# A change to a kernel

A Trainium2 kernel in Tile for eight cores. Each change is traced through the code before it is run; then its result is given, and at the end why.

## The inputs

From the reference program:

~~~python
D_MODEL = 1024
BATCH = 1
SEQ = 2048
DEPTH = 2
PLE_DIM = 256
RET_HEADS = 4
RET_HEAD_DIM = 128
SB_HEADS = 4
SB_HEAD_DIM = 128
RET_WIDTH = RET_HEADS * RET_HEAD_DIM
SB_WIDTH = SB_HEADS * SB_HEAD_DIM
EVEN_WIDTH = RET_WIDTH + SB_WIDTH
EVEN_PROJ = 4 * RET_WIDTH + 4 * SB_WIDTH
RET_CHUNK = 128
SB_BLOCK = 128
ROPE_BASE = 10000.0
RWKV_HEAD_DIM = 64
RWKV_HEADS = D_MODEL // RWKV_HEAD_DIM
DECAY_LORA = 64
ICLR_LORA = 64
VRES_LORA = 32
N_EVEN = (DEPTH + 1) // 2
N_ODD = DEPTH // 2
N_VRES = max(N_ODD - 1, 0)
RMS_EPS = 1e-6
GN_EPS = 1e-5
LNX_EPS = 64e-5
kernel_name = "hybrid_retention_stickbreak_rwkv7_ple"
_drawn_inputs = setup_float32
def setup_float32(seed: int = 0) -> dict:
    key = jax.random.key(0)
    ks = jax.random.split(key, 32)
    nrm = lambda kk, shape, s: jax.random.normal(kk, shape, jnp.float32) * s
    uni = lambda kk, shape: jax.random.uniform(kk, shape, jnp.float32)
    D = D_MODEL
    return {
        "x": nrm(ks[0], (BATCH, SEQ, D), 1.0),
        "p": nrm(ks[1], (DEPTH, BATCH, SEQ, PLE_DIM), 1.0),
        "norm_gain": 1.0 + nrm(ks[2], (DEPTH, D), 0.1),
        "final_gain": 1.0 + nrm(ks[3], (D,), 0.1),
        "ple_proj": nrm(ks[4], (DEPTH, PLE_DIM, D), PLE_DIM ** -0.5),
        "ple_gate": nrm(ks[5], (DEPTH, D, D), D ** -0.5),
        "even_w_in": nrm(ks[6], (N_EVEN, D, EVEN_PROJ), D ** -0.5),
        "even_w_out": nrm(ks[7], (N_EVEN, EVEN_WIDTH, D), EVEN_WIDTH ** -0.5),
        "ret_gn_gain": 1.0 + nrm(ks[8], (N_EVEN, RET_WIDTH), 0.1),
        "odd_mu": uni(ks[9], (N_ODD, 6, D)),
        "odd_w_in": nrm(ks[10], (N_ODD, 4, D, D), D ** -0.5),
        "odd_w_out": nrm(ks[11], (N_ODD, D, D), D ** -0.5),
        "rwkv_w0": -6.0 + 5.0 * uni(ks[12], (N_ODD, D)),
        "rwkv_w1": nrm(ks[13], (N_ODD, D, DECAY_LORA), D ** -0.5),
        "rwkv_w2": nrm(ks[14], (N_ODD, DECAY_LORA, D), 0.1 * DECAY_LORA ** -0.5),
        "rwkv_a0": nrm(ks[15], (N_ODD, D), 0.1),
        "rwkv_a1": nrm(ks[16], (N_ODD, D, ICLR_LORA), D ** -0.5),
        "rwkv_a2": nrm(ks[17], (N_ODD, ICLR_LORA, D), 0.1 * ICLR_LORA ** -0.5),
        "rwkv_v0": 1.0 + nrm(ks[18], (N_VRES, D), 0.1),
        "rwkv_v1": nrm(ks[19], (N_VRES, D, VRES_LORA), D ** -0.5),
        "rwkv_v2": nrm(ks[20], (N_VRES, VRES_LORA, D), 0.1 * VRES_LORA ** -0.5),
        "rwkv_k_k": 0.85 + nrm(ks[21], (N_ODD, D), 0.1),
        "rwkv_k_a": 1.0 + nrm(ks[22], (N_ODD, D), 0.1),
        "rwkv_r_k": nrm(ks[23], (N_ODD, RWKV_HEADS, RWKV_HEAD_DIM), 0.1),
        "rwkv_lnx_gain": 1.0 + nrm(ks[24], (N_ODD, D), 0.1),
        "rwkv_lnx_bias": nrm(ks[25], (N_ODD, D), 0.02),
    }
def setup_float32(seed=0):
    import zlib
    import numpy as np
    out = dict(_drawn_inputs(seed))
    spreads = {}
    factors = {'rwkv_w1': 8.0,
     'rwkv_w2': 8.0,
     'rwkv_a0': 3.966,
     'rwkv_a1': 3.974,
     'rwkv_a2': 4.009,
     'rwkv_lnx_bias': 8.0}
    for name, (base, spread) in spreads.items():
        noise = np.random.default_rng([zlib.crc32(name.encode()), seed]).standard_normal(out[name].shape)
        drawn = base * np.exp(spread * noise) if base else spread * noise
        out[name] = __import__('jax').numpy.asarray(drawn.astype(out[name].dtype))
    for name, factor in factors.items():
        out[name] = (out[name] * factor).astype(out[name].dtype)
    return out
def setup_inputs():
    return {k: jnp.asarray(v).astype(jnp.bfloat16) for k, v in setup_float32(0).items()}
~~~

## The kernel

This version passes the check below. Parts that the changes do not touch are left out, as marked.

~~~python
import numpy as np
import concourse.bass as bass
from concourse import mybir
from contextlib import ExitStack
from concourse.libnrt import PhysicalAddress, get_dma_mask_from_physical, logical_to_physical_core_id
BF = mybir.dt.bfloat16
F32 = mybir.dt.float32
AF = mybir.ActivationFunctionType
OP = mybir.AluOpType
PSUM = bass.MemoryType.PSUM
G8 = [list(range(8))]
def input_shard_spec():
    return {
        "ret_gn_gain": (None, ("core_a", "core_b")),
        "rwkv_lnx_gain": (None, ("core_a", "core_b", "hbm")),
    }
def _core_consts():
    out = np.zeros((8, 128, 900), np.float64)
    half = 64
    inv = (np.float32(10000.0) ** (-np.arange(half, dtype=np.float32) / np.float32(half))).astype(np.float32)
    ar = np.arange(128)
    for c in range(8):
# ... lines 23 to 46 left out
def _shared_consts():
    P = 128
# ... lines 49 to 71 left out
    def lvl(b):
        return ((tt // (2 * b) == ss // (2 * b)) & ((tt // b) % 2 == 1) & ((ss // b) % 2 == 0)).astype(float)
# ... lines 74 to 78 left out
def kernel(tc, ins, outs):
    nc = tc.nc
    V, A, Pl, T = nc.vector, nc.scalar, nc.gpsimd, nc.tensor
# ... lines 82 to 85 left out
    es = ExitStack()
    def flat(ap, s):
        return ap.rearrange(s)
    with es:
# ... lines 90 to 92 left out
        def open_pool(stack, name, bufs=1):
            return stack.enter_context(tc.tile_pool(name=name, bufs=bufs, reuse_waits="tile"))
# ... lines 95 to 102 left out
        sc = cst.tile([128, 1664], BF, name="sc")
        nc.scalar.dma_start(out=sc[:, 0:128], in_=sc_dram[:, 0:128])
        vr0 = act.tile([2, 1024], BF, name="vr0")
        nc.scalar.dma_start(out=vr0[:], in_=ins["norm_gain"][:, :])
        xn = act.tile([128, 3, 1024], BF, name="xn", tag="xn")
# ... lines 108 to 113 left out
        vr = act.tile([16, 1024], BF, name="vr")
        V.memset(vr[:], 0.0)
        Pl.dma_start(out=vr[2:8, :], in_=ins["odd_mu"][0, :, :])
        for r, nm in ((8, "rwkv_w0"), (9, "rwkv_a0"), (10, "rwkv_k_k"), (11, "rwkv_k_a"), (13, "rwkv_lnx_bias")):
            Pl.dma_start(out=vr[r:r + 1, :], in_=ins[nm][:, :])
        Pl.dma_start(out=vr[12:13, :], in_=ins["rwkv_r_k"][:, :, :].rearrange("a h n -> a (h n)"))
        Pl.dma_start(out=vr[14:15, 0:128], in_=ins["ret_gn_gain"][:, :])
        nc.scalar.dma_start(out=vr[15:16, 0:128], in_=ins["rwkv_lnx_gain"][:, :])
        def load_w(src, tag, n, bufs, eng, pool=None):
            t = (pool or wp).tile([128, 8, n], BF, name=tag, tag=tag, bufs=bufs)
            eng.dma_start(out=t[:], in_=src.rearrange("(k p) f -> p k f", p=128))
            return t
        win = ins["even_w_in"]
        W = {}
        cc = cst.tile([128, 1028], F32, name="cc")
        pn = act.tile([128, 2, 2, 256], BF, name="pn")
        pnh = act.tile([1, 256], BF, name="pnh")
        def load0(q):
            W[q] = load_w(win[0, :, 512 * q:512 * q + 512], "wb", 512, 6, nc.sync)
# ... lines 133 to 140 left out
        def load_ple(l):
            t = wp.tile([128, 2, 1024], BF, name=f"wple{l}", tag=f"wple{l}")
            nc.sync.dma_start(out=t[:], in_=ins["ple_proj"][l].rearrange("(k p) f -> p k f", p=128))
            wple.append(t)
# ... lines 145 to 152 left out
        maskB = sc[:, 1024:1152]
        I64 = sc[:, 1152:1216]
        nm1 = sc[:, 1216:1280]
        sg1T = sc[:, 1280:1344]
        sgl = [sc[:, 1344 + 64 * k:1408 + 64 * k] for k in range(5)]
        epsr = cst.tile([128, 4], F32, name="epsr")
# ... lines 159 to 163 left out
        p2 = pl0.enter_context(tc.tile_pool(name="p2", bufs=3, space=PSUM))
        p1 = pl0.enter_context(tc.tile_pool(name="p1", bufs=2, space=PSUM))
        def ps2(dt=F32):
            return p2.tile([128, 1024 if dt == F32 else 2048], dt, name="ps2", tag="ps2")
        def ps1(dt=F32):
            return p1.tile([128, 512 if dt == F32 else 1024], dt, name="ps1", tag="ps1")
        ss0 = cst.tile([128, 4], F32, name="ss0x")
        V.memset(ss0[:], 1024.0)
        sqx = act.tile([128, 3, 1024], BF, name="sqx", tag="sB")
# ... lines 173 to 180 left out
        vt0 = cst.tile([128, 8, 2], F32, name="vt0")
# ... lines 182 to 185 left out
        hn = a0.tile([128, 8, 258], BF, name="hn", tag="hn")
# ... lines 187 to 197 left out
        def halo_hn():
            V.tensor_tensor(hn[:, :, 256:257], ph[:, 0:8].unsqueeze(2), vt0[:, :, 0:1], op=OP.mult)
        xT = a0.tile([128, 8, 258], BF, name="xT")
        def raw_xT():
            pt = ps2(BF)
            ptv = pt[:].rearrange("p (k t) -> p k t", k=8)
            for k in range(8):
                for t in range(2):
                    T.transpose(ptv[:, k, 128 * t:128 * t + 128], xn[:, t, 128 * k:128 * k + 128], ident)
            A.copy(xT[:, :, 0:256], ptv)
            ph = ps1()
            for k in range(8):
                T.matmul(ph[:, k:k + 1], lhsT=xn[0:1, 2, 128 * k:128 * k + 128], rhs=sc[0:1, 0:1], start=True, stop=True)
            V.tensor_copy(xT[:, :, 256:257], ph[:, 0:8].unsqueeze(2))
        vt = cst.tile([128, 8, 16], F32, name="vt")
        def make_vt():
            pv = ps1(BF)
            for k in range(8):
                T.transpose(pv[:, 16 * k:16 * k + 16], vr[:, 128 * k:128 * k + 128], sc[0:16, 0:16])
            V.tensor_copy(vt[:], pv[:, 0:128].rearrange("p (k v) -> p k v", k=8))
        sA = act.tile([128, 8, 896], BF, name="sA", tag="sA")
        rA = a0.tile([128, 8, 896], BF, name="rA", tag="rA")
        sB = act.tile([128, 8, 640], BF, name="sB", tag="sB")
        rB = a0.tile([128, 8, 640], BF, name="rB", tag="rB")
        def exchange(dst, src):
            with tc.collective(replica_groups=G8, shared_outs=[dst[:]], sems=1) as c:
                (r,) = c.sems
                n = c.remote_dma_broadcast_einops(dst[:], src[:], remote_sem=r, rearrange="R p S f -> S p R f")
                c.wait_inc(r, n, acquire=[dst[:]])
        def nat(q):
            ps = ps2()
            for t in range(2):
                for k in range(8):
                    T.matmul(ps[:, 512 * t:512 * t + 512], lhsT=hn[:, k, 128 * t:128 * t + 128], rhs=W[q][:, k, :], start=(k == 0), stop=(k == 7))
            return ps
        def rope(ps, name):
            o = act.tile([128, 2, 4, 128], BF, name=name, tag="qk")
            t1 = act.tile([128, 2, 4, 128], BF, name="t1", tag="t1")
            t2 = act.tile([128, 2, 4, 128], BF, name="t2", tag="t2")
# ... lines 237 to 246 left out
        def head_tr(src):
            ps = ps1(BF)
            for h in range(4):
                for t in range(2):
                    T.transpose(ps[:, 256 * h + 128 * t:256 * h + 128 * t + 128], src[:, t, h, :], ident)
            return ps
        def dup(buf, o, n):
            bv = buf[:].rearrange("p (h d) f -> p h d f", d=2)
            V.tensor_copy(bv[:, :, 1, o:o + n], bv[:, :, 0, o:o + n])
        def d0(buf, o, n):
            return buf[:].rearrange("p (h d) f -> p h d f", d=2)[:, :, 0, o:o + n]
# ... lines 258 to 273 left out
        def projT(q, w, evac):
            ps = ps2()
            for h in range(4):
                for k in range(8):
                    T.matmul(ps[:, 256 * h:256 * h + 256], lhsT=W[q][:, k, 128 * h:128 * h + 128], rhs=hn[:, k, 0:256], start=(k == 0), stop=(k == 7))
            return ps
# ... lines 280 to 288 left out
        fence = cst.tile([1, 8], BF, name="fence")
# ... lines 290 to 296 left out
        sg0 = a0.tile([128, 8, 258], BF, name="sg0", tag="sg0")
        def gate0(qi, hh):
            q = (3, 7)[qi]
            ps = ps2()
            psv = ps[:].rearrange("p (a f) -> p a f", a=2)
            for a in range(2):
                h = 2 * hh + a
                for k in range(8):
                    T.matmul(psv[:, a, 0:257], lhsT=W[q][:, k, 128 * h:128 * h + 128], rhs=hn[:, k, 0:257], start=(k == 0), stop=(k == 7))
            f = 4 * qi + 2 * hh
            A.activation(sg0[:, f:f + 2, 0:257], psv[:, :, 0:257], AF.Sigmoid)
            V.tensor_tensor(sg0[:, f:f + 2, 0:257], psv[:, :, 0:257], sg0[:, f:f + 2, 0:257], op=OP.mult)
# ... lines 309 to 314 left out
        pT = act0.tile([128, 2, 2, 258], BF, name="pT")
# ... lines 316 to 326 left out
        sR = a0.tile([128, 8, 130], BF, name="sR")
        rR = a0.tile([128, 8, 130], BF, name="rR")
        sS = a0.tile([128, 8, 130], BF, name="sS")
        rS = a0.tile([128, 8, 130], BF, name="rS")
        V.memset(sR[:], 0.0)
        mneg = act.tile([128, 256], BF, name="mneg")
        V.tensor_copy(mneg[:], cc[:, 640:896])
        V.memset(sS[:], 0.0)
        kd = act.tile([128, 8, 2, 128], BF, name="kd")
        for t in range(2):
            V.tensor_scalar(kd[:, :, t, :], rA[:, :, 384 + 128 * t:512 + 128 * t], cc[:, 896 + t:897 + t], None, op0=OP.mult)
        sm = act.tile([128, 8, 2, 128], BF, name="sm", tag="sm")
# ... lines 339 to 350 left out
        Sf = act.tile([128, 7, 128], F32, name="Sf")
# ... lines 352 to 357 left out
        Sb = act.tile([128, 7, 128], BF, name="Sb")
        A.copy(Sb[:], Sf[:])
        qd = act.tile([128, 8, 128], BF, name="qd", tag="qd")
# ... lines 361 to 370 left out
        zero = act.tile([128, 512], BF, name="zero")
# ... lines 372 to 375 left out
        R = [[act.tile([128, 512], BF, name=f"R{h}{v}") for v in range(2)] for h in range(2)]
# ... lines 377 to 382 left out
        def dims(k):
            J, hf = tasks[k]
            i0 = max(J, 4 * hf)
            return J, hf, i0, 4 * hf + 4, (4 * hf + 4 - i0) * 128, (i0 - 4 * hf) * 128
        def s_z(k):
            J, hf, i0, i1, n, c0 = dims(k)
            z = ps2()
            zv = z[:].rearrange("p (b q) -> p b q", b=2)
            for b in (1, 0):
                T.matmul(zv[:, b, 0:n], lhsT=rB[:, J, 128 + 128 * b:256 + 128 * b], rhs=rB[:, i0:i1, 0:128], start=True, stop=False, skip_group_check=True)
                if i0 == J:
                    T.matmul(zv[:, b, 0:128], lhsT=ident, rhs=mneg[:, 128 * b:128 * b + 128], start=False, stop=False, skip_group_check=True)
            st[k] = [zv, None, None, None]
        def s_min(k):
            n = dims(k)[4]
            e1 = sb.tile([128, 2, 512], F32, name="e1", tag="e1")
            V.tensor_scalar(e1[:, :, 0:n], st[k][0][:, :, 0:n], 40.0, None, op0=OP.min)
            st[k][1] = e1
        def s_ln(k):
            n = dims(k)[4]
            e1 = st[k][1]
            A.activation(e1[:, :, 0:n], e1[:, :, 0:n], AF.Exp)
            A.activation(e1[:, :, 0:n], e1[:, :, 0:n], AF.Ln, bias=1.0)
        def s_max(k):
            n = dims(k)[4]
            sp = sb.tile([128, 2, 512], BF, name="sp", tag="sp", bufs=3)
            V.tensor_tensor(sp[:, :, 0:n], st[k][1][:, :, 0:n], st[k][0][:, :, 0:n], op=OP.max)
            st[k][2] = sp
        def s_mm2(k):
            J, hf, i0, i1, n, c0 = dims(k)
            zv, sp = st[k][0], st[k][2]
            for b in (1, 0):
                T.matmul(zv[:, b, 0:n], lhsT=nL, rhs=sp[:, b, 0:n], start=False, stop=False, skip_group_check=True)
                if b == 0:
                    T.matmul(zv[:, b, 0:n], lhsT=nones, rhs=sp[:, 1, 0:n], start=False, stop=False, skip_group_check=True)
            for b in (1, 0):
                T.matmul(zv[:, b, 0:n], lhsT=nones, rhs=R[hf][ver[hf]][:, c0:c0 + n], start=False, stop=True, skip_group_check=True)
        def s_R(k):
            J, hf, i0, i1, n, c0 = dims(k)
            sp = st[k][2]
            if J > 0:
                old, new = R[hf][ver[hf]], R[hf][1 - ver[hf]]
                V.tensor_tensor(new[:, c0:c0 + n], old[:, c0:c0 + n], sp[:, 1, 0:n], op=OP.add)
                V.tensor_tensor(new[:, c0:c0 + n], new[:, c0:c0 + n], sp[:, 0, 0:n], op=OP.add)
                ver[hf] = 1 - ver[hf]
        def s_w(k):
            n = dims(k)[4]
            w = sb.tile([128, 2, 512], BF, name="w", tag="w")
            A.activation(w[:, :, 0:n], st[k][0][:, :, 0:n], AF.Exp)
            st[k][3] = w
        def s_av(k):
            J, hf, i0, i1, n, c0 = dims(k)
            w = st[k][3]
            for b in (1, 0):
                T.matmul(oacc[hf][:, c0:c0 + n], lhsT=rB[:, J, 384 + 128 * b:512 + 128 * b], rhs=w[:, b, 0:n], start=False, stop=(J == 0 and b == 0), skip_group_check=True)
            del st[k]
        W1 = {}
        owin = ins["odd_w_in"]
        def load1(q, hf):
            W1[q, hf] = load_w(owin[0, q, :, 512 * hf:512 * hf + 512], "wb", 512, 6, nc.sync)
        lw1 = wp.tile([128, 8, 128], BF, name="lw1")
        nc.sync.dma_start(out=lw1[:, :, 0:64], in_=ins["rwkv_w1"][0].rearrange("(k p) f -> p k f", p=128))
        nc.sync.dma_start(out=lw1[:, :, 64:128], in_=ins["rwkv_a1"][0].rearrange("(k p) f -> p k f", p=128))
        lw2 = wp.tile([64, 2, 1024], BF, name="lw2")
# ... lines 447 to 450 left out
        o16 = act.tile([128, 1024], BF, name="o16", tag="o16")
# ... lines 452 to 458 left out
        od = act.tile([128, 1024], BF, name="od")
        V.tensor_tensor(od[:], o16[:], pm[:], op=OP.subtract)
        osq = act.tile([128, 1024], BF, name="osq", tag="o16")
# ... lines 462 to 468 left out
        orl = act.tile([128, 1024], F32, name="orl", tag="sm")
        A.activation(orl[:], pvv[:], AF.Ln, bias=epsr[:, 0:1])
        orr = act.tile([128, 1024], BF, name="orr", tag="qd")
        A.activation(orr[:], orl[:], AF.Exp, scale=-0.5)
        NT = len(tasks)
# ... lines 474 to 498 left out
        mx = act.tile([128, 8, 258], BF, name="mx", tag="mx")
        def mix(kind, r2):
            rv2 = r2[:].rearrange("p (h q) f -> p h q f", q=2)
            for pp in range(2):
                V.tensor_tensor(mx[:, 4 * kind:4 * kind + 4, 128 * pp:128 * pp + 128], rv2[:, :, pp, 0:128], sg0[:, 4 * kind:4 * kind + 4, 128 * pp:128 * pp + 128], op=OP.mult)
            V.tensor_tensor(mx[:, 4 * kind:4 * kind + 4, 256:257], rv2[:, :, 1, 128:129], sg0[:, 4 * kind:4 * kind + 4, 256:257], op=OP.mult)
        h1p = act.tile([128, 8, 258], F32, name="h1p", tag="h1p")
        h1b = act.tile([128, 8, 258], BF, name="h1b", tag="h1b")
        ple = act.tile([128, 8, 258], BF, name="ple", tag="ple")
        def pairT(w, rhs, ks, wd, f):
            ps = ps2()
            psv = ps[:].rearrange("p (a f) -> p a f", a=2)
            for a in range(2):
                for n, k in enumerate(ks):
                    T.matmul(psv[:, a, 0:wd], lhsT=w[:, k, 128 * (f + a):128 * (f + a) + 128], rhs=rhs(k), start=(n == 0), stop=(n == len(ks) - 1))
            return psv
# ... lines 515 to 526 left out
        fgb = cst.tile([128, 1024], BF, name="fgb")
# ... lines 528 to 531 left out
        sgg = act.tile([128, 8, 258], BF, name="sgg", tag="sgg")
        h2 = act0.tile([128, 8, 258], BF, name="h2", tag="h2")
        sq1 = act.tile([128, 8, 258], BF, name="sq", tag="sq")
        hn1 = act0.tile([128, 8, 258], BF, name="hn1", tag="hn1")
# ... lines 536 to 546 left out
        ms = act0.tile([128, 260], F32, name="ms", tag="ms")
        A.preload_act_table_set("natural_log_exp_and_others")
        A.activation(ms[:, 0:257], pss[:, 0:257], AF.Ln, scale=1.0 / 1024, bias=epsr[:, 3:4])
        rstd = act0.tile([128, 260], BF, name="rstd", tag="rstd")
# ... lines 551 to 560 left out
        xx = act.tile([128, 8, 256], BF, name="xx")
        V.tensor_tensor(xx[:, :, 1:256], hn1[:, :, 0:255], hn1[:, :, 1:256], op=OP.subtract)
        V.tensor_tensor(xx[:, :, 0:1], hn1[:, :, 256:257], hn1[:, :, 0:1], op=OP.subtract)
        def lerp_scale(pi, on_act):
            xs = act.tile([128, 8, 256], BF, name="xs", tag="xs", bufs=2)
            for k in range(8):
                if on_act:
                    A.mul(xs[:, k, :], xx[:, k, :], vt[:, k, 2 + pi:3 + pi])
                else:
                    V.tensor_scalar(xs[:, k, :], xx[:, k, :], vt[:, k, 2 + pi:3 + pi], None, op0=OP.mult)
            return xs
        def lerp_add(xs):
            V.tensor_tensor(xs[:], xs[:], hn1[:, :, 0:256], op=OP.add)
            return xs
        def lerp(pi):
            return lerp_add(lerp_scale(pi, False))
        big = {}
        def buf(nm, dt=BF, tag=None, pool=None):
            t = (pool or act).tile([128, 8, 256], dt, name=nm, tag=tag or nm)
            big[nm] = t
            return t
# ... lines 582 to 585 left out
        def proj1(xs, q):
            r = []
            for hf in range(2):
                ps = ps2()
                for a in range(4):
                    for k in range(8):
                        T.matmul(ps[:, 256 * a:256 * a + 256], lhsT=W1[q, hf][:, k, 128 * a:128 * a + 128], rhs=xs[:, k, :], start=(k == 0), stop=(k == 7))
                yield hf, ps
        def lora_up(i, src, dst):
            for f in range(0, 8, 4):
                ps = ps2()
                for a in range(4):
                    T.matmul(ps[:, 256 * a:256 * a + 256], lhsT=lw2[:, i, 128 * (f + a):128 * (f + a) + 128], rhs=src[:], start=True, stop=True)
                for a in range(4):
                    A.activation(dst[:, f + a, :], ps[:, 256 * a:256 * a + 256], AF.Sigmoid, bias=vt[:, f + a, 8 + i:9 + i])
        omka = cst.tile([128, 8], F32, name="omka")
        V.tensor_scalar(omka[:], vt[:, :, 11], -1.0, 1.0, op0=OP.mult, op1=OP.add)
        ple1 = act0.tile([128, 2, 1032], BF, name="ple1")
# ... lines 604 to 609 left out
        rsm = act.tile([128, 2048], BF, name="rsm", tag="ksm")
# ... lines 611 to 617 left out
        tw = act.tile([64, 256], BF, name="tw")
# ... lines 619 to 627 left out
        ta = act.tile([64, 256], BF, name="ta")
# ... lines 629 to 638 left out
        sC = act.tile([128, 8, 1296], BF, name="sC")
        rC = a1s.tile([128, 8, 1296], BF, name="rC")
        scf = act.tile([128, 8, 8], F32, name="scf")
# ... lines 642 to 646 left out
        f1 = act.tile([128, 3, 8, 256], BF, name="f1", tag="f1")
# ... lines 648 to 661 left out
        V.tensor_tensor(ksq, kkT, kkT, op=OP.mult)
        pbs = []
        for hf in range(2):
# ... lines 665 to 667 left out
            ksm = act.tile([128, 1024], F32, name="ksm", tag="ksm", bufs=1)
# ... lines 669 to 678 left out
        vT = act.tile([128, 8, 512], BF, name="vT", tag="F1")[:, :, 0:256]
        for hf, ps in proj1(xv, 2):
            A.copy(hv(vT, hf), p4(ps))
        V.tensor_tensor(kkT, kkT, rkn, op=OP.mult)
# ... lines 683 to 687 left out
        xg = act.tile([128, 8, 256], BF, name="xs", tag="xs", bufs=2)
# ... lines 689 to 726 left out
        act = a1s
        pl1 = ExitStack()
        p2 = pl1.enter_context(tc.tile_pool(name="q2", bufs=3, space=PSUM))
        p1 = pl1.enter_context(tc.tile_pool(name="q1", bufs=2, space=PSUM))
        l1c = ExitStack()
        sc2 = open_pool(l1c, "sc2", 3)
        rcf = act.tile([128, 8, 8], F32, name="rcf")
        V.tensor_tensor(rcf[:], rC[:, :, 1280:1288], rC[:, :, 1288:1296], op=OP.add)
        dcy = act.tile([128, 33], F32, name="dcy")
        grf = act.tile([128, 33], F32, name="grf")
        V.memset(grf[:], 0.0)
        V.tensor_copy(grf[:, 0:32].rearrange("p (r n) -> p r n", r=8), rcf[:, :, 4:8])
        V.tensor_tensor(dcy[:, 0:32].rearrange("p (r n) -> p r n", r=8), rcf[:, :, 0:4], grf[:, 1:33].rearrange("p (r n) -> p r n", r=8), op=OP.add)
        A.activation(dcy[:, 0:32], dcy[:, 0:32], AF.Exp, scale=-cdec)
        s4 = wm.tile([128, 8, 256], BF, name="s4")
        r4 = wm.tile([128, 8, 256], BF, name="r4")
        Sst = act.tile([128, 33, 64], BF, name="Sst")
        V.memset(Sst[:, 0, :], 0.0)
        def mk(nm, w, dt=BF, bufs=4):
            return sc2.tile([128, w], dt, name=nm, tag=nm, bufs=bufs)
        b8 = lambda m, w: m.unsqueeze(1).broadcast_to([128, 8, w])
        hj = lambda h, j: 4 * h + j
        q8 = lambda t: t[:].rearrange("p (q t) -> p q t", q=8)
        cj = lambda t: t[:].rearrange("p (c j f) -> p c j f", c=2, j=4)
        qs = [(h, j, c) for j in range(4) for h in range(2) for c in range(2)]
        def group(g):
            def rv(h, j, off, lo, n):
                return rC[64 * h:64 * h + 64, 2 * g + j // 2, off + 128 * (j % 2) + lo:off + 128 * (j % 2) + lo + n]
            def vn(c, j, h):
                o = 1024 + 128 * (j % 2) + 64 * h
                return rC[64 * c:64 * c + 64, 2 * g + j // 2, o:o + 64]
            def kr2(h, j, c):
                o = 128 * (j % 2) + 64 * c
                return rC[64 * h:64 * h + 64, 2 * g + j // 2, 0:512].rearrange("p (a t) -> p a t", a=2)[:, :, o:o + 64]
# ... lines 761 to 764 left out
            AM = mk("AM", 1024)
            AMv = AM[:].rearrange("p (q a t) -> p q a t", q=8, a=2)
            V.tensor_tensor(AM[:].rearrange("p (q f) -> p q f", q=8), psA[:].rearrange("p (q f) -> p q f", q=8), b8(maskA, 128), op=OP.mult)
            IAT = mk("IAT", 512)
            V.tensor_tensor(q8(IAT), AMv[:, :, 0, :], b8(I64, 64), op=OP.add)
            yield 0.5, 1.5, 0
            psC = ps2()
            for (h, j, c) in qs:
                o = 512 * h + 64 * j
                T.matmul(psC[64 * c:64 * c + 64, o:o + 64], lhsT=rv(h, j, 0, 64 * c, 64), rhs=rv(h, j, 512, 64 * c, 64), start=True, stop=True)
            TX = mk("TX", 1024, bufs=5)
            TXv = TX[:].rearrange("p (a q t) -> p a q t", a=2, q=8)
            t0 = mk("Xs", 512)
            V.tensor_tensor(t0[:].rearrange("p (h j t) -> p h j t", h=2, j=4), psC[:].rearrange("p (h j t) -> p h j t", h=2, j=8)[:, :, 0:4, :], nm1.unsqueeze(1).unsqueeze(1).broadcast_to([128, 2, 4, 64]), op=OP.mult)
            V.tensor_tensor(TXv[:, 0], q8(t0), b8(I64, 64), op=OP.add)
            V.tensor_tensor(TXv[:, 1], q8(IAT), b8(sg1T, 64), op=OP.mult)
            yield 0.3, 1.3, 0
            for li in range(5):
                px = ps1()
                for (h, j, c) in qs:
                    q = hj(h, j)
                    T.matmul(px[64 * c:64 * c + 64, 64 * q:64 * q + 64], lhsT=IAT[64 * c:64 * c + 64, 64 * q:64 * q + 64], rhs=TX[64 * c:64 * c + 64, 64 * q:64 * q + 64], start=True, stop=True)
                Xs = mk("Xs", 512)
                V.tensor_tensor(q8(Xs), q8(px), b8(sgl[li], 64), op=OP.mult)
                yield 0.45, 0.65, 0
                if li == 1:
                    psB = ps2()
                    for (h, j, c) in qs:
                        o = 512 * h + 128 * j
                        T.matmul(psB[64 * c:64 * c + 64, o:o + 128].rearrange("p (a t) -> p a t", a=2), lhsT=rv(h, j, 768, 64 * c, 64), rhs=kr2(h, j, c), start=True, stop=True)
                if li == 0:
                    ptr = ps2(BF)
                    for ti, off in enumerate((0, 512, 768)):
# ... lines 798 to 801 left out
                pt2 = ps2()
                for (h, j, c) in qs:
                    q = hj(h, j)
                    rr = slice(64 * c, 64 * c + 64)
                    if li < 4:
                        T.matmul(pt2[rr, 64 * q:64 * q + 64], lhsT=TX[rr, 512 + 64 * q:576 + 64 * q], rhs=Xs[rr, 64 * q:64 * q + 64], start=True, stop=True)
                    T.matmul(pt2[rr, 512 + 64 * q:576 + 64 * q], lhsT=Xs[rr, 64 * q:64 * q + 64], rhs=TX[rr, 512 + 64 * q:576 + 64 * q], start=True, stop=True)
                TX = mk("TX", 1024, bufs=5)
                if li < 4:
                    A.copy(TX[:], pt2[:])
                else:
                    A.copy(TX[:, 512:1024], pt2[:, 512:1024])
                if li == 1:
                    BR = mk("WU", 1024)
                    A.copy(BR[:], psB[:])
                    BM = mk("BM", 1024)
                    Pl.tensor_tensor(BM[:].rearrange("p (q f) -> p q f", q=8), BR[:].rearrange("p (q f) -> p q f", q=8), b8(maskB, 128), op=OP.mult)
                    yield 1.4, 0, 1.9
                elif li == 0:
                    RHS = mk("RHS", 1024)
# ... lines 822 to 825 left out
                    A.mul(nb[:], ptr[:, 512:1024], -1.0)
                    A.copy(kn[:], ptr[:, 1024:1536])
                    yield 2.2, 0, 2.7
                else:
                    yield 0.9, 0, 0.95
            pz = ps1()
            for (h, j, c) in qs:
                q = hj(h, j)
                rr = slice(64 * c, 64 * c + 64)
                T.matmul(pz[rr, 64 * q:64 * q + 64], lhsT=BM[rr, 128 * q:128 * q + 64], rhs=vn(c, j, h), start=True, stop=True)
            A.copy(RHS[:].rearrange("p (q a f) -> p q a f", q=8, a=2)[:, :, 1, :], q8(pz))
            yield 0.45, 0, 0.55
            pw2 = ps2()
            for (h, j, c) in qs:
                q = hj(h, j)
                rr = slice(64 * c, 64 * c + 64)
                T.matmul(pw2[rr, 128 * q:128 * q + 128], lhsT=TX[rr, 512 + 64 * q:576 + 64 * q], rhs=RHS[rr, 128 * q:128 * q + 128], start=True, stop=True)
            WU = mk("WU", 1024)
            A.copy(WU[:], pw2[:])
            yield 0.9, 0, 0.95
            pp = ps2()
            pq2 = ps2()
            rr = lambda c: slice(64 * c, 64 * c + 64)
            for (h, j, c) in qs:
                q = hj(h, j)
                T.matmul(pp[rr(h), 512 * c + 64 * j:512 * c + 64 * j + 64], lhsT=WU[rr(c), 128 * q:128 * q + 64], rhs=nb[rr(c), 128 * j + 64 * h:128 * j + 64 * h + 64], start=True, stop=True)
            for (h, j, c) in qs:
                q = hj(h, j)
                T.matmul(pp[rr(h), 512 * c + 256 + 64 * j:512 * c + 64 * j + 320], lhsT=WU[rr(c), 128 * q:128 * q + 64], rhs=AM[rr(c), 128 * q + 64:128 * q + 128], start=True, stop=True)
            for (h, j, c) in qs:
                q = hj(h, j)
                o = 512 * c + 64 * j
                T.matmul(pq2[rr(h), o:o + 64], lhsT=kn[rr(c), 128 * j + 64 * h:128 * j + 64 * h + 64], rhs=vn(c, j, h), start=True, stop=False)
                T.matmul(pq2[rr(h), o:o + 64], lhsT=nb[rr(c), 128 * j + 64 * h:128 * j + 64 * h + 64], rhs=WU[rr(c), 128 * q + 64:128 * q + 128], start=False, stop=True)
            for (h, j, c) in qs:
                q = hj(h, j)
                o = 512 * c + 256 + 64 * j
                T.matmul(pq2[rr(h), o:o + 64], lhsT=vn(c, j, h), rhs=BM[rr(c), 128 * q + 64:128 * q + 128], start=True, stop=False)
                T.matmul(pq2[rr(h), o:o + 64], lhsT=WU[rr(c), 128 * q + 64:128 * q + 128], rhs=AM[rr(c), 128 * q + 64:128 * q + 128], start=False, stop=True)
            PT = mk("PT", 512, bufs=4)
            pqv = pq2[:].rearrange("p (c a j f) -> p c a j f", c=2, a=2, j=4)
            YI = mk("YI", 512, bufs=4)
            A.copy(cj(YI), pqv[:, :, 1])
            ppv = pp[:].rearrange("p (c a j f) -> p c a j f", c=2, a=2, j=4)
            V.tensor_tensor(cj(PT), ppv[:, :, 0], I64.unsqueeze(1).unsqueeze(1).broadcast_to([128, 2, 4, 64]), op=OP.add)
            R2 = mk("R2", 512, bufs=4)
            rtv = rC[:, 2 * g:2 * g + 2, 256:512].rearrange("p r (j c f) -> p r j c f", j=2, c=2)
            QD = mk("QD", 512)
            dv = dcy[:, 8 * g:8 * g + 8].rearrange("p (j c) -> p c j", c=2).unsqueeze(3).broadcast_to([128, 2, 4, 64])
            V.tensor_tensor(cj(QD), pqv[:, :, 0], dv, op=OP.mult)
            for c in range(2):
                V.tensor_tensor(cj(R2)[:, c].rearrange("p (r j) f -> p r j f", r=2), ppv[:, c, 1].rearrange("p (r j) f -> p r j f", r=2), rtv[:, :, :, c, :], op=OP.add)
            passed.add(g)
            yield 2.2, 2.0, 0.6
            while chained[0] < g:
                yield None
            for j in range(4):
                for c in range(2):
# ... lines 884 to 886 left out
                    for h in range(2):
                        T.matmul(pcn[rr(h), o:o + 64], lhsT=cj(PT)[rr(h), c, j, :], rhs=Sst[rr(h), n, :], start=True, stop=True)
                    V.scalar_tensor_tensor(Sst[:, n + 1, :], pcn[:, o:o + 64], dcy[:, n:n + 1], cj(QD)[:, c, j, :], op0=OP.mult, op1=OP.add)
                    if n == 8 * g + 7:
                        chained[0] = g + 1
                    yield 0.1, 0.15, 0
            py = ps1()
            for (h, j, c) in qs:
                q = hj(h, j)
                o = 256 * c + 64 * j
                T.matmul(py[rr(h), o:o + 64], lhsT=Sst[rr(h), 8 * g + 2 * j + c, :], rhs=cj(R2)[rr(h), c, j, :], start=True, stop=True)
            y16 = mk("y16", 512, bufs=1)
            V.tensor_tensor(y16[:], py[:], YI[:], op=OP.add)
            yield 0.5, 0.65, 0
            pmn = ps1()
            T.matmul(pmn[:], lhsT=bones64, rhs=y16[:], start=True, stop=True)
            yd = mk("yd", 512, bufs=1)
            V.tensor_tensor(yd[:], y16[:], pmn[:], op=OP.subtract)
            ysq = mk("ysq", 512, bufs=1)
            V.tensor_tensor(ysq[:], yd[:], yd[:], op=OP.mult)
            yield 0.4, 1.1, 0
            pvr = ps1()
            T.matmul(pvr[:], lhsT=bones64, rhs=ysq[:], start=True, stop=True)
            yr = mk("yr", 512, F32, 1)
            A.activation(yr[:], pvr[:], AF.Ln, bias=epsr[:, 1:2])
            A.activation(yr[:], yr[:], AF.Exp, scale=-0.5)
            yield 0.4, 0, 1.4
            for c in range(2):
                V.scalar_tensor_tensor(s4[:, 2 * g:2 * g + 2, :].rearrange("p r (j c f) -> p (r j) c f", j=2, c=2)[:, :, c, :], cj(yd)[:, c], vt[:, 0, 15:16], cj(yr)[:, c], op0=OP.mult, op1=OP.mult)
            yield 0, 1.1, 0
        chained = [0]
        passed = set()
        gens = [group(g) for g in range(4)]
        ready = {g: 3.0 * g for g in range(4)}
        blocked = set()
        tp = tv = ta_ = 0.0
        while ready:
            g = min((x for x in ready if x not in blocked), key=lambda x: (max(ready[x], tp), x))
            was = chained[0]
            try:
                cost = next(gens[g])
            except StopIteration:
                del ready[g]
                continue
            if cost is None:
                blocked.add(g)
                continue
            st0 = max(tp, ready[g])
            tp = st0 + cost[0]
            fin = [tp]
            if cost[1]:
                tv = max(tv, tp + 0.2) + cost[1]
                fin.append(tv)
            if cost[2]:
                ta_ = max(ta_, tp + 0.2) + cost[2]
                fin.append(ta_)
            ready[g] = max(fin) + 0.2
            print('MODEL', g, round(st0,1), [round(x,2) for x in cost], round(ready[g],1))
            if chained[0] != was:
                for b in blocked:
                    ready[b] = max(ready[b], ready[g])
                blocked = set()
# ... lines 949 to 956 left out
        zz = act.tile([128, 128], BF, name="zz")
# ... lines 958 to 967 left out
        fo = act.tile([128, 2, 1024], BF, name="fo")
        fall = act.tile([128, 8, 1024], BF, name="fall0")
        fall1 = act.tile([128, 8, 1024], BF, name="fall1")
        A.preload_act_table_set("sigmoid_and_others")
        ss = act.tile([128, 4], F32, name="ssf")
        Pl.memset(fall[:, 1:8, :], 0.0)
        Pl.memset(fall1[:, 1:8, :], 0.0)
        nhalf = act.tile([128, 1], F32, name="nhalf")
# ... lines 976 to 980 left out
        for t in range(2):
# ... lines 982 to 988 left out
            gt = act.tile([128, 1024], BF, name=f"gt{t}", tag=f"gt{t}")
            A.activation(gt[:], pg[:], AF.Sigmoid)
            V.tensor_tensor(gt[:], ple1[:, t, 0:1024], gt[:], op=OP.mult)
            h4 = act.tile([128, 1024], BF, name=f"h4{t}", tag=f"h4{t}")
# ... lines 993 to 1020 left out
~~~

## The check

Each version is built for the chip and then run in the instruction-level simulator with its race detector on. The run must end, and the outputs must be finite and agree with the reference within bounds. A version can fail by a data race, a semaphore race, a deadlock, NaN or inf, wrong values, a read of memory that it has not written, or a refusal by the build. The simulator fills memory that was never written with NaN and refuses most reads of bytes that still belong to an earlier tile. Tile gives a tile its slot at its first write; tiles of one tag take their slots in the order in which the code first writes them, while other ready work may be reordered; a deadlock over slots is found when the kernel is built.

## Change 1, to the kernel above

~~~diff
--- before.py
+++ after.py
@@ -9,6 +9,7 @@
 OP = mybir.AluOpType
 PSUM = bass.MemoryType.PSUM
 G8 = [list(range(8))]
+STEPS = "002011000120101201301102300202130210212311010021030320102030101031321210213213013121223232031232212323331333333232321233"
 def input_shard_spec():
     return {
         "ret_gn_gain": (None, ("core_a", "core_b")),
@@ -726,8 +727,8 @@
         wgate1 = [load_w(ins["ple_gate"][1, :, 512 * a:512 * a + 512], "wb", 512, 6, nc.sync) for a in range(2)]
         act = a1s
         pl1 = ExitStack()
-        p2 = pl1.enter_context(tc.tile_pool(name="q2", bufs=3, space=PSUM))
-        p1 = pl1.enter_context(tc.tile_pool(name="q1", bufs=2, space=PSUM))
+        p2 = pl1.enter_context(tc.tile_pool(name="q2", bufs=2, space=PSUM))
+        p1 = pl1.enter_context(tc.tile_pool(name="q1", bufs=4, space=PSUM))
         l1c = ExitStack()
         sc2 = open_pool(l1c, "sc2", 3)
         rcf = act.tile([128, 8, 8], F32, name="rcf")
@@ -738,6 +739,9 @@
         V.tensor_copy(grf[:, 0:32].rearrange("p (r n) -> p r n", r=8), rcf[:, :, 4:8])
         V.tensor_tensor(dcy[:, 0:32].rearrange("p (r n) -> p r n", r=8), rcf[:, :, 0:4], grf[:, 1:33].rearrange("p (r n) -> p r n", r=8), op=OP.add)
         A.activation(dcy[:, 0:32], dcy[:, 0:32], AF.Exp, scale=-cdec)
+        XL = [sc2.tile([128, 512], BF, name=f"XL{i}", bufs=1) for i in range(5)]
+        for x_ in XL:
+            Pl.tensor_copy(x_[:].rearrange("p (q t) -> p q t", q=8), I64.unsqueeze(1).broadcast_to([128, 8, 64]))
         s4 = wm.tile([128, 8, 256], BF, name="s4")
         r4 = wm.tile([128, 8, 256], BF, name="r4")
         Sst = act.tile([128, 33, 64], BF, name="Sst")
@@ -749,6 +753,7 @@
         q8 = lambda t: t[:].rearrange("p (q t) -> p q t", q=8)
         cj = lambda t: t[:].rearrange("p (c j f) -> p c j f", c=2, j=4)
         qs = [(h, j, c) for j in range(4) for h in range(2) for c in range(2)]
+        rr = lambda c: slice(64 * c, 64 * c + 64)
         def group(g):
             def rv(h, j, off, lo, n):
                 return rC[64 * h:64 * h + 64, 2 * g + j // 2, off + 128 * (j % 2) + lo:off + 128 * (j % 2) + lo + n]
@@ -767,31 +772,38 @@
             V.tensor_tensor(AM[:].rearrange("p (q f) -> p q f", q=8), psA[:].rearrange("p (q f) -> p q f", q=8), b8(maskA, 128), op=OP.mult)
             IAT = mk("IAT", 512)
             V.tensor_tensor(q8(IAT), AMv[:, :, 0, :], b8(I64, 64), op=OP.add)
-            yield 0.5, 1.5, 0
+            yield
             psC = ps2()
             for (h, j, c) in qs:
                 o = 512 * h + 64 * j
                 T.matmul(psC[64 * c:64 * c + 64, o:o + 64], lhsT=rv(h, j, 0, 64 * c, 64), rhs=rv(h, j, 512, 64 * c, 64), start=True, stop=True)
-            TX = mk("TX", 1024, bufs=5)
+            TX = mk("TX", 1024)
             TXv = TX[:].rearrange("p (a q t) -> p a q t", a=2, q=8)
-            t0 = mk("Xs", 512)
+            t0 = mk("t0", 512, bufs=1)
             V.tensor_tensor(t0[:].rearrange("p (h j t) -> p h j t", h=2, j=4), psC[:].rearrange("p (h j t) -> p h j t", h=2, j=8)[:, :, 0:4, :], nm1.unsqueeze(1).unsqueeze(1).broadcast_to([128, 2, 4, 64]), op=OP.mult)
             V.tensor_tensor(TXv[:, 0], q8(t0), b8(I64, 64), op=OP.add)
             V.tensor_tensor(TXv[:, 1], q8(IAT), b8(sg1T, 64), op=OP.mult)
-            yield 0.3, 1.3, 0
+            yield
             for li in range(5):
+                b = 2 << li
+                half = lambda ap, w: ap.rearrange("p (n w b) -> p n w b", w=2, b=b)[:, :, w, :]
+                X = XL[li]
                 px = ps1()
                 for (h, j, c) in qs:
                     q = hj(h, j)
-                    T.matmul(px[64 * c:64 * c + 64, 64 * q:64 * q + 64], lhsT=IAT[64 * c:64 * c + 64, 64 * q:64 * q + 64], rhs=TX[64 * c:64 * c + 64, 64 * q:64 * q + 64], start=True, stop=True)
-                Xs = mk("Xs", 512)
-                V.tensor_tensor(q8(Xs), q8(px), b8(sgl[li], 64), op=OP.mult)
-                yield 0.45, 0.65, 0
-                if li == 1:
-                    psB = ps2()
-                    for (h, j, c) in qs:
-                        o = 512 * h + 128 * j
-                        T.matmul(psB[64 * c:64 * c + 64, o:o + 128].rearrange("p (a t) -> p a t", a=2), lhsT=rv(h, j, 768, 64 * c, 64), rhs=kr2(h, j, c), start=True, stop=True)
+                    T.matmul(px[rr(c), 32 * q:32 * q + 32].rearrange("p (n b) -> p n b", b=b), lhsT=IAT[rr(c), 64 * q:64 * q + 64], rhs=half(TX[rr(c), 64 * q:64 * q + 64], 0), start=True, stop=True)
+                V.tensor_tensor(half(X[:], 0).rearrange("p (q n) b -> p q n b", q=8), px[:, 0:256].rearrange("p (q n b) -> p q n b", q=8, b=b), half(sgl[li], 0).unsqueeze(1).broadcast_to([128, 8, 32 // b, b]), op=OP.mult)
+                yield
+                pt2 = ps1()
+                for (h, j, c) in qs:
+                    q = hj(h, j)
+                    if li < 4:
+                        T.matmul(pt2[rr(c), 32 * q:32 * q + 32].rearrange("p (n b) -> p n b", b=b), lhsT=TX[rr(c), 512 + 64 * q:576 + 64 * q], rhs=half(X[rr(c), 64 * q:64 * q + 64], 0), start=True, stop=True)
+                    T.matmul(pt2[rr(c), 256 + 32 * q:288 + 32 * q].rearrange("p (n b) -> p n b", b=b), lhsT=X[rr(c), 64 * q:64 * q + 64], rhs=half(TX[rr(c), 512 + 64 * q:576 + 64 * q], 1), start=True, stop=True)
+                if li < 4:
+                    A.copy(half(TX[:, 0:512], 0), pt2[:, 0:256].rearrange("p (n b) -> p n b", b=b))
+                A.copy(half(TX[:, 512:1024], 1), pt2[:, 256:512].rearrange("p (n b) -> p n b", b=b))
+                yield
                 if li == 0:
                     ptr = ps2(BF)
                     for ti, off in enumerate((0, 512, 768)):
@@ -799,25 +811,6 @@
                             o = 512 * ti + 128 * j
                             src = rC[:, 2 * g + j // 2, off + 128 * (j % 2):off + 128 * (j % 2) + 128]
                             T.transpose(ptr[:, o:o + 128], src, ident)
-                pt2 = ps2()
-                for (h, j, c) in qs:
-                    q = hj(h, j)
-                    rr = slice(64 * c, 64 * c + 64)
-                    if li < 4:
-                        T.matmul(pt2[rr, 64 * q:64 * q + 64], lhsT=TX[rr, 512 + 64 * q:576 + 64 * q], rhs=Xs[rr, 64 * q:64 * q + 64], start=True, stop=True)
-                    T.matmul(pt2[rr, 512 + 64 * q:576 + 64 * q], lhsT=Xs[rr, 64 * q:64 * q + 64], rhs=TX[rr, 512 + 64 * q:576 + 64 * q], start=True, stop=True)
-                TX = mk("TX", 1024, bufs=5)
-                if li < 4:
-                    A.copy(TX[:], pt2[:])
-                else:
-                    A.copy(TX[:, 512:1024], pt2[:, 512:1024])
-                if li == 1:
-                    BR = mk("WU", 1024)
-                    A.copy(BR[:], psB[:])
-                    BM = mk("BM", 1024)
-                    Pl.tensor_tensor(BM[:].rearrange("p (q f) -> p q f", q=8), BR[:].rearrange("p (q f) -> p q f", q=8), b8(maskB, 128), op=OP.mult)
-                    yield 1.4, 0, 1.9
-                elif li == 0:
                     RHS = mk("RHS", 1024)
                     RHv = RHS[:].rearrange("p (h j a f) -> p h j a f", h=2, j=4, a=2)
                     nb = mk("nb", 512)
@@ -825,60 +818,64 @@
                     A.copy(RHv[:, :, :, 0, :], ptr[:, 0:512].rearrange("p (j h f) -> p h j f", j=4, h=2))
                     A.mul(nb[:], ptr[:, 512:1024], -1.0)
                     A.copy(kn[:], ptr[:, 1024:1536])
-                    yield 2.2, 0, 2.7
-                else:
-                    yield 0.9, 0, 0.95
-            pz = ps1()
-            for (h, j, c) in qs:
-                q = hj(h, j)
-                rr = slice(64 * c, 64 * c + 64)
-                T.matmul(pz[rr, 64 * q:64 * q + 64], lhsT=BM[rr, 128 * q:128 * q + 64], rhs=vn(c, j, h), start=True, stop=True)
-            A.copy(RHS[:].rearrange("p (q a f) -> p q a f", q=8, a=2)[:, :, 1, :], q8(pz))
-            yield 0.45, 0, 0.55
+                    yield
+                if li == 1:
+                    psB = ps2()
+                    for (h, j, c) in qs:
+                        o = 512 * h + 128 * j
+                        T.matmul(psB[64 * c:64 * c + 64, o:o + 128].rearrange("p (a t) -> p a t", a=2), lhsT=rv(h, j, 768, 64 * c, 64), rhs=kr2(h, j, c), start=True, stop=True)
+                    BR = mk("WU", 1024)
+                    A.copy(BR[:], psB[:])
+                    BM = mk("BM", 1024)
+                    Pl.tensor_tensor(BM[:].rearrange("p (q f) -> p q f", q=8), BR[:].rearrange("p (q f) -> p q f", q=8), b8(maskB, 128), op=OP.mult)
+                    yield
+                if li == 3:
+                    pz = ps1()
+                    for (h, j, c) in qs:
+                        q = hj(h, j)
+                        T.matmul(pz[rr(c), 64 * q:64 * q + 64], lhsT=BM[rr(c), 128 * q:128 * q + 64], rhs=vn(c, j, h), start=True, stop=True)
+                    A.copy(RHS[:].rearrange("p (q a f) -> p q a f", q=8, a=2)[:, :, 1, :], q8(pz))
+                    yield
             pw2 = ps2()
             for (h, j, c) in qs:
                 q = hj(h, j)
-                rr = slice(64 * c, 64 * c + 64)
-                T.matmul(pw2[rr, 128 * q:128 * q + 128], lhsT=TX[rr, 512 + 64 * q:576 + 64 * q], rhs=RHS[rr, 128 * q:128 * q + 128], start=True, stop=True)
+                T.matmul(pw2[rr(c), 128 * q:128 * q + 128], lhsT=TX[rr(c), 512 + 64 * q:576 + 64 * q], rhs=RHS[rr(c), 128 * q:128 * q + 128], start=True, stop=True)
             WU = mk("WU", 1024)
             A.copy(WU[:], pw2[:])
-            yield 0.9, 0, 0.95
+            yield
             pp = ps2()
             pq2 = ps2()
-            rr = lambda c: slice(64 * c, 64 * c + 64)
             for (h, j, c) in qs:
                 q = hj(h, j)
                 T.matmul(pp[rr(h), 512 * c + 64 * j:512 * c + 64 * j + 64], lhsT=WU[rr(c), 128 * q:128 * q + 64], rhs=nb[rr(c), 128 * j + 64 * h:128 * j + 64 * h + 64], start=True, stop=True)
             for (h, j, c) in qs:
                 q = hj(h, j)
-                T.matmul(pp[rr(h), 512 * c + 256 + 64 * j:512 * c + 64 * j + 320], lhsT=WU[rr(c), 128 * q:128 * q + 64], rhs=AM[rr(c), 128 * q + 64:128 * q + 128], start=True, stop=True)
-            for (h, j, c) in qs:
-                q = hj(h, j)
                 o = 512 * c + 64 * j
                 T.matmul(pq2[rr(h), o:o + 64], lhsT=kn[rr(c), 128 * j + 64 * h:128 * j + 64 * h + 64], rhs=vn(c, j, h), start=True, stop=False)
                 T.matmul(pq2[rr(h), o:o + 64], lhsT=nb[rr(c), 128 * j + 64 * h:128 * j + 64 * h + 64], rhs=WU[rr(c), 128 * q + 64:128 * q + 128], start=False, stop=True)
+            PT = mk("PT", 512)
+            ppv = pp[:].rearrange("p (c a j f) -> p c a j f", c=2, a=2, j=4)
+            pqv = pq2[:].rearrange("p (c a j f) -> p c a j f", c=2, a=2, j=4)
+            V.tensor_tensor(cj(PT), ppv[:, :, 0], I64.unsqueeze(1).unsqueeze(1).broadcast_to([128, 2, 4, 64]), op=OP.add)
+            QD = mk("QD", 512)
+            dv = dcy[:, 8 * g:8 * g + 8].rearrange("p (j c) -> p c j", c=2).unsqueeze(3).broadcast_to([128, 2, 4, 64])
+            V.tensor_tensor(cj(QD), pqv[:, :, 0], dv, op=OP.mult)
+            yield
+            for (h, j, c) in qs:
+                q = hj(h, j)
+                T.matmul(pp[rr(h), 512 * c + 256 + 64 * j:512 * c + 64 * j + 320], lhsT=WU[rr(c), 128 * q:128 * q + 64], rhs=AM[rr(c), 128 * q + 64:128 * q + 128], start=True, stop=True)
             for (h, j, c) in qs:
                 q = hj(h, j)
                 o = 512 * c + 256 + 64 * j
                 T.matmul(pq2[rr(h), o:o + 64], lhsT=vn(c, j, h), rhs=BM[rr(c), 128 * q + 64:128 * q + 128], start=True, stop=False)
                 T.matmul(pq2[rr(h), o:o + 64], lhsT=WU[rr(c), 128 * q + 64:128 * q + 128], rhs=AM[rr(c), 128 * q + 64:128 * q + 128], start=False, stop=True)
-            PT = mk("PT", 512, bufs=4)
-            pqv = pq2[:].rearrange("p (c a j f) -> p c a j f", c=2, a=2, j=4)
-            YI = mk("YI", 512, bufs=4)
-            A.copy(cj(YI), pqv[:, :, 1])
-            ppv = pp[:].rearrange("p (c a j f) -> p c a j f", c=2, a=2, j=4)
-            V.tensor_tensor(cj(PT), ppv[:, :, 0], I64.unsqueeze(1).unsqueeze(1).broadcast_to([128, 2, 4, 64]), op=OP.add)
-            R2 = mk("R2", 512, bufs=4)
+            R2 = mk("R2", 512)
             rtv = rC[:, 2 * g:2 * g + 2, 256:512].rearrange("p r (j c f) -> p r j c f", j=2, c=2)
-            QD = mk("QD", 512)
-            dv = dcy[:, 8 * g:8 * g + 8].rearrange("p (j c) -> p c j", c=2).unsqueeze(3).broadcast_to([128, 2, 4, 64])
-            V.tensor_tensor(cj(QD), pqv[:, :, 0], dv, op=OP.mult)
             for c in range(2):
                 V.tensor_tensor(cj(R2)[:, c].rearrange("p (r j) f -> p r j f", r=2), ppv[:, c, 1].rearrange("p (r j) f -> p r j f", r=2), rtv[:, :, :, c, :], op=OP.add)
-            passed.add(g)
-            yield 2.2, 2.0, 0.6
-            while chained[0] < g:
-                yield None
+            YI = mk("YI", 512)
+            A.copy(cj(YI), pqv[:, :, 1])
+            yield
             for j in range(4):
                 for c in range(2):
                     pcn = ps1()
@@ -887,65 +884,34 @@
                     for h in range(2):
                         T.matmul(pcn[rr(h), o:o + 64], lhsT=cj(PT)[rr(h), c, j, :], rhs=Sst[rr(h), n, :], start=True, stop=True)
                     V.scalar_tensor_tensor(Sst[:, n + 1, :], pcn[:, o:o + 64], dcy[:, n:n + 1], cj(QD)[:, c, j, :], op0=OP.mult, op1=OP.add)
-                    if n == 8 * g + 7:
-                        chained[0] = g + 1
-                    yield 0.1, 0.15, 0
+                    yield
             py = ps1()
             for (h, j, c) in qs:
                 q = hj(h, j)
                 o = 256 * c + 64 * j
                 T.matmul(py[rr(h), o:o + 64], lhsT=Sst[rr(h), 8 * g + 2 * j + c, :], rhs=cj(R2)[rr(h), c, j, :], start=True, stop=True)
-            y16 = mk("y16", 512, bufs=1)
+            y16 = mk("IAT", 512)
             V.tensor_tensor(y16[:], py[:], YI[:], op=OP.add)
-            yield 0.5, 0.65, 0
+            yield
             pmn = ps1()
             T.matmul(pmn[:], lhsT=bones64, rhs=y16[:], start=True, stop=True)
-            yd = mk("yd", 512, bufs=1)
+            yd = mk("nb", 512)
             V.tensor_tensor(yd[:], y16[:], pmn[:], op=OP.subtract)
-            ysq = mk("ysq", 512, bufs=1)
+            ysq = mk("kn", 512)
             V.tensor_tensor(ysq[:], yd[:], yd[:], op=OP.mult)
-            yield 0.4, 1.1, 0
+            yield
             pvr = ps1()
             T.matmul(pvr[:], lhsT=bones64, rhs=ysq[:], start=True, stop=True)
-            yr = mk("yr", 512, F32, 1)
+            yr = mk("RHS", 512, F32)
             A.activation(yr[:], pvr[:], AF.Ln, bias=epsr[:, 1:2])
             A.activation(yr[:], yr[:], AF.Exp, scale=-0.5)
-            yield 0.4, 0, 1.4
+            yield
             for c in range(2):
                 V.scalar_tensor_tensor(s4[:, 2 * g:2 * g + 2, :].rearrange("p r (j c f) -> p (r j) c f", j=2, c=2)[:, :, c, :], cj(yd)[:, c], vt[:, 0, 15:16], cj(yr)[:, c], op0=OP.mult, op1=OP.mult)
-            yield 0, 1.1, 0
-        chained = [0]
-        passed = set()
+            yield
         gens = [group(g) for g in range(4)]
-        ready = {g: 3.0 * g for g in range(4)}
-        blocked = set()
-        tp = tv = ta_ = 0.0
-        while ready:
-            g = min((x for x in ready if x not in blocked), key=lambda x: (max(ready[x], tp), x))
-            was = chained[0]
-            try:
-                cost = next(gens[g])
-            except StopIteration:
-                del ready[g]
-                continue
-            if cost is None:
-                blocked.add(g)
-                continue
-            st0 = max(tp, ready[g])
-            tp = st0 + cost[0]
-            fin = [tp]
-            if cost[1]:
-                tv = max(tv, tp + 0.2) + cost[1]
-                fin.append(tv)
-            if cost[2]:
-                ta_ = max(ta_, tp + 0.2) + cost[2]
-                fin.append(ta_)
-            ready[g] = max(fin) + 0.2
-            print('MODEL', g, round(st0,1), [round(x,2) for x in cost], round(ready[g],1))
-            if chained[0] != was:
-                for b in blocked:
-                    ready[b] = max(ready[b], ready[g])
-                blocked = set()
+        for x in STEPS:
+            next(gens[int(x)])
         exchange(r4, s4)
         l1c.close()
         act = open_pool(l1b, "fin")
~~~

### Trace

1. Hunks in order.
 - `STEPS`: a string of group digits that replaces the cost-driven loop.
 - PSUM pools: `q2` from 3 to 2 slots, `q1` from 2 to 4.
 - `XL`: five [128,512] BF tiles in `sc2`, filled by `Pl` with `I64`.
 - `rr` moves out of `group`.
 - First segments: bare yields, `TX` with 4 slots, `t0` with its own tag and one slot.
 - Level loop: half-width `px`/`pt2` in `ps1`, `X = XL[li]`, `TX` updated in place.
 - `ptr`, `psB` and `pz` move to after the copies at li 0, 1 and 3.
 - `pp`/`pq2` are split over a yield; the `chained` guard goes.
 - `y16`, `yd`, `ysq`, `yr` take tags `IAT`, `nb`, `kn`, `RHS`.

2. Does `STEPS` match the yields? Per group: 2, then 10 in the levels, 3 extras (li 0, 1, 3), 1 after `WU`, 2 around the split, 8 in the chain, 4 at the end: 30. The string splits into twelve tens. Cumulative counts (groups 0,1,2,3) are 10,6,3,1 after 20 digits; 16,11,9,4 after 40; 25,16,12,7 after 60; 29,24,16,11 after 80; 30,28,25,17 after 100; 30,30,30,30 after 120. There is no StopIteration and no unfinished group.

3. PSUM: `ps2` is 4096 bytes, two banks, times 2; `ps1` is one bank, times 4. Four plus four banks equals eight. It fits exactly.

4. Can a held `ps2` block another group? `pp` and `pq2` both live from segment 17 to 18 and fill `q2`. Segments 1 (its `psA` line is left out), 2, 5, 8, 16 and 17 are the possible users of `ps2`. Windows by string position: group 0 is 43–45, with group 1's segment 14 (`px`) between; group 1 is 61–63, with group 0's segment 26 between; group 2 is 83–85, with group 1's segment 26; group 3 is 100–102, with group 2's segment 26. Only `ps1` is asked for in between, and each `ps1` tile is consumed in its own segment. No cycle over slots.

5. Does the state chain survive without `chained`? Chain segments are 19–26. Group 0's 26 is at position 62, group 1's 19 at 66. Group 1's 26 is at 84, group 2's 19 at 86. Group 2's 26 is at 101, group 3's 19 at 103. So every `Sst[:, n, :]` is written in code before it is read, n = 0 by the memset.

6. `XL[li]` is one tile for all groups: can group B overwrite it between group A's write and A's `pt2` matmuls? Tile would order such accesses faithfully and the values would be wrong. Write/read positions for groups 0 to 3:
 - li 0 (segments 3,4): 4–7, 10–13, 16–24, 32–40.
 - li 1 (6,7): 9–12, 18–21, 30–34, 52–59.
 - li 2 (9,10): 17–20, 31–35, 39–47, 67–75.
 - li 3 (11,12): 23–26, 38–41, 53–57, 78–81.
 - li 4 (14,15): 29–33, 44–48, 70–73, 89–92.
 No two windows of one level overlap. Tile's tracked dependencies then carry the RAW and WAR between `V` and `T`.

7. Is the halved algebra equal? Old: X = px∘sgl, T becomes T·X, and its transpose becomes Xᵀ·Tᵀ. The printed `lvl` has odd t block, even s block, so off-diagonal entries lie in even-block columns, half 0. Columns of half 1 in X are unit vectors, which the `I64` fill supplies and no later write touches. T·X therefore changes only columns of half 0. T is block diagonal at size b, so rows in even blocks stay and rows in odd blocks change: columns of half 1 in Tᵀ. The copies write exactly `half(TX[:, 0:512], 0)` and `half(TX[:, 512:1024], 1)`. With b = 2, 4, 8, 16, 32 following the initial b = 1 step, the levels match five `sgl` masks; the construction of `sgl` is left out, and the verdict does not rest on guessing its bytes beyond the old recurrence requiring a unit diagonal.

8. Shapes. At li 0, b = 2: `half` of 64 columns is [64,16,2], `px` takes 32 columns as [64,16,2]; for all 512 columns n = 128, split as q = 8, n = 16. At li 2, b = 8: n = 4 per q. At li 4, b = 32: n = 1, [128,8,1,32]. `pt2[:, 0:256]` as (n b) has 512/(2b) blocks, as the destination does. At li 4 the first half of `pt2` is neither written nor read. All read columns of `px` have writers for both partition halves. The mask operand has three free dims, as `rtv` has in the kept `R2` add, so the form is already exercised on VectorE.

9. In-place `TX`: could the copy into T spoil the second product? Both matmul sets read before the copies in code, and the copies wait on them. The next `px` reads T with new and kept columns, both correct.

10. Legality and first writers. `Pl.tensor_copy` reads `I64` in SBUF and writes SBUF; no PSUM operand reaches GpSimd, which the Trainium skill's PSUM page forbids. `A.copy` reads fp32 PSUM and writes SBUF. Matmul operands start at partition 0 or 64 and outputs at the same. `XL` tiles carry no tag, but names differ; `R{h}{v}` tiles in a pool of one buffer are likewise distinct by name and all stay live, so five slots result.

11. Reused tags. `IAT`: four `IAT` (last at position 19), then `y16` from 64; group 0's `IAT` ends at segment 14. `nb`/`kn`: last original at 50, first `yd`/`ysq` at 72, originals last read in segment 17. `RHS`: last original at 50, `yr` at 79, last read in segment 16; 512 fp32 equals 1024 bf16, 2048 bytes. `WU` order is BR0 (14), BR1 (22), WU0 (36), BR2 (37), WU1 (55), BR3 (65), WU2 (76), WU3 (95); the fifth takes BR0's slot after `BM`, and WU0's is free after 45. No wait points forward.

12. PSUM flags in the split: each `pq2` pair runs start then accumulate back to back, so the bit clearing of the next `start=True`, which the Trainium skill's PSUM page puts at bank × quadrant, never lands between them. It clears bits, not data, so the first halves stay readable. VectorE reads of one half against later TensorE writes into the same bank are serialised by Tile's bank tracking.

13. Moved reads: `BM` is made in segment 8, `pz` reads it in 13; `RHS` is made in 5, its second part written in 13, read in 16. `QD` and `PT` precede the chain; `R2` and `YI` precede 27. Space falls: `TX` −2048, `Xs` −4096, `y16`/`yd`/`ysq` −3072, `yr` −2048, `t0` +1024, `XL` +5120.

14. The left-out tail may use `ps2` with two slots; its lines are not shown, so nothing is concluded. Weighing: no fault was found. The riskiest new access is the shared `X = XL[li]`, closed by the order in `STEPS` (step 6); next is holding both `q2` slots, closed in step 4. The forecast is a pass.

Verdict before the run: it passes the check (chance of passing: 86 in 100).

### Result

The version passed the check.

## Why change 1 passed

A near version deadlocked:

~~~text
concourse.bass_interp.DeadlockException: Deadlock detected!
Tile y16_3924 (needed by I-3925, InstTensorTensor from kernel.py::894) is waiting for a slot of tag 'y16' (without tag= or offset=, a tile's tag is its name) of pool 'sc2' (bufs=1); all of that tag's slots are held by y16_3905.
If the tiles on a line above must be live at the same time, raise bufs= for their tag or give some of them another tag.
Core 0, ins I-3929, InstTensorTensor from kernel.py::899 deadlocked waiting for instruction I-3925, InstTensorTensor from kernel.py::894 to start in instruction I-3929
[cut]
~~~

From that version to this one:

~~~diff
--- before.py
+++ after.py
@@ -891,17 +891,17 @@
                 o = 256 * c + 64 * j
                 T.matmul(py[rr(h), o:o + 64], lhsT=Sst[rr(h), 8 * g + 2 * j + c, :], rhs=cj(R2)[rr(h), c, j, :], start=True, stop=True)
-            y16 = mk("y16", 512, bufs=1)
+            y16 = mk("IAT", 512)
             V.tensor_tensor(y16[:], py[:], YI[:], op=OP.add)
             yield
             pmn = ps1()
             T.matmul(pmn[:], lhsT=bones64, rhs=y16[:], start=True, stop=True)
-            yd = mk("yd", 512, bufs=1)
+            yd = mk("nb", 512)
             V.tensor_tensor(yd[:], y16[:], pmn[:], op=OP.subtract)
-            ysq = mk("ysq", 512, bufs=1)
+            ysq = mk("kn", 512)
             V.tensor_tensor(ysq[:], yd[:], yd[:], op=OP.mult)
             yield
             pvr = ps1()
             T.matmul(pvr[:], lhsT=bones64, rhs=ysq[:], start=True, stop=True)
-            yr = mk("yr", 512, F32, 1)
+            yr = mk("RHS", 512, F32)
             A.activation(yr[:], pvr[:], AF.Ln, bias=epsr[:, 1:2])
             A.activation(yr[:], yr[:], AF.Exp, scale=-0.5)
~~~

The tightest place is the tail of `group`, where `STEPS` sets the order and the old one-buffer tags no longer fit it. Counting one segment per `next`, group 2 writes `y16` at position 112 and reads it at 114; group 3 writes its own at 113 and reads it at 115.

The near version keeps `mk("y16", 512, bufs=1)`, so group 3's tile needs the slot that group 2 still holds. The message says this: `y16_3924` waits on `y16_3905`, and I-3929, the `yd` subtract, waits for I-3925, the `y16` add, to start. The `yd` subtract that frees the slot stands behind that add in VectorE's order. The two tiles being those of groups 3 and 2 is likely, from `STEPS`.

The rule, from the message: tiles live together under one tag need as many `bufs`. `mk("IAT", 512)` has four slots, and their last reads, in segment 14, come at 29, 44, 70 and 89, before the `y16` writes at 64, 93, 112 and 113.

`yd` would break likewise with one buffer (not run): group 1's lives from 98 to 117, group 2's is written at 114. `mk("nb", 512)` closes that.

In the kernel before the change the same `bufs=1` lines followed the cost-driven loop with its `chained` guard; `STEPS` replaced that order.

On a chip. No chip run of this version is shown, and a pass in the simulator leaves that open.

The trace in hindsight. The forecast was right. Step 11 decided it: `IAT`, `nb`, `kn` and `RHS` have four slots each, and the original tiles are read for the last time before the new ones need the slots. It did not set out that the tails of groups 2 and 3 overlap at 112 to 115, which is why the retagging was needed. 

The recount of segments, level windows, `WU` order and bytes agrees. The pass settles, for the simulator, the doubt about the left-out users of `ps2` in step 14 and the left-out `sgl` masks in step 7, and step 4's left-out `psA` line. The message also supports step 10: without `tag=`, a tile's tag is its name.

To carry over. When a fixed interleaving replaces a guarded schedule, list for each one-buffer tag the positions of first write and last read per group; two overlapping spans whose release sits behind the next write on one engine whose order is fixed deadlock.
